# A change to a kernel

A Trainium2 kernel in raw Bass. Each change is traced through the code before it is run; then its result is given, and at the end why.

## The inputs

From the reference program:

~~~python
D_MODEL = 1024
BATCH = 1
SEQ = 1024
DEPTH = 1
DEC_BATCH = 1
DEC_SEQ = 64
PAST_LEN = 512
CHUNK = 64
D_A = 512
D_B = 512
CONV_A = 31
CONV_B = 3
D_FF = 2816
CONV_F = 3
D_IN = 2 * D_A + 3 * D_B + 2 * D_MODEL
RMS_EPS = 1e-6
LN_EPS = 1e-5
kernel_name = "gated_parallel_conv_streaming_encoder"
_drawn_inputs = setup_inputs
def setup_inputs(seed: int = 0) -> dict:
    key = jax.random.key(seed)
    ks = jax.random.split(key, 24)
    f32 = jnp.float32
    nrm = lambda k, shape, s: jax.random.normal(k, shape, f32) * s
    return {
        "x_prompt": nrm(ks[0], (BATCH, SEQ, D_MODEL), 1.0),
        "x_sample": nrm(ks[1], (DEC_BATCH, DEC_SEQ, D_MODEL), 1.0),
        "cache_conv_a": nrm(ks[2], (DEPTH, DEC_BATCH, CONV_A - 1, D_A), 0.5),
        "cache_conv_b": nrm(ks[3], (DEPTH, DEC_BATCH, CONV_B - 1, D_B), 0.5),
        "cache_ffn_conv": nrm(ks[4], (DEPTH, DEC_BATCH, CONV_F - 1, D_FF), 0.5),
        "norm1_g": 1.0 + nrm(ks[5], (DEPTH, D_MODEL), 0.02),
        "w_in": nrm(ks[6], (DEPTH, D_MODEL, D_IN), D_MODEL ** -0.5),
        "b_gate": nrm(ks[7], (DEPTH, 2 * D_MODEL), 0.02),
        "dw_a": nrm(ks[8], (DEPTH, CONV_A, D_A), CONV_A ** -0.5),
        "b_dw_a": nrm(ks[9], (DEPTH, D_A), 0.02),
        "ln_a_g": 1.0 + nrm(ks[10], (DEPTH, D_A), 0.02),
        "ln_a_b": nrm(ks[11], (DEPTH, D_A), 0.02),
        "w_a_out": nrm(ks[12], (DEPTH, D_A, D_MODEL), D_A ** -0.5),
        "dw_b": nrm(ks[13], (DEPTH, CONV_B, D_B), CONV_B ** -0.5),
        "w_b_out": nrm(ks[14], (DEPTH, D_B, D_MODEL), D_B ** -0.5),
        "w_o": nrm(ks[15], (DEPTH, D_MODEL, D_MODEL), D_MODEL ** -0.5),
        "norm2_g": 1.0 + nrm(ks[16], (DEPTH, D_MODEL), 0.02),
        "w_up": nrm(ks[17], (DEPTH, D_MODEL, 2 * D_FF), D_MODEL ** -0.5),
        "dw_f": nrm(ks[18], (DEPTH, CONV_F, D_FF), CONV_F ** -0.5),
        "w_down": nrm(ks[19], (DEPTH, D_FF, D_MODEL), D_FF ** -0.5),
        "final_g": 1.0 + nrm(ks[20], (D_MODEL,), 0.02),
    }
def setup_inputs(seed=0):
    import zlib
    import numpy as np
    out = dict(_drawn_inputs(seed))
    spreads = {}
    factors = {'b_gate': 8.0,
     'b_dw_a': 4.783,
     'ln_a_g': 7.39,
     'ln_a_b': 8.0,
     'norm2_g': 2.858,
     'final_g': 8.677,
     'cache_conv_b': 3.299}
    for name, (base, spread) in spreads.items():
        noise = np.random.default_rng([zlib.crc32(name.encode()), seed]).standard_normal(out[name].shape)
        drawn = base * np.exp(spread * noise) if base else spread * noise
        out[name] = __import__('jax').numpy.asarray(drawn.astype(out[name].dtype))
    for name, factor in factors.items():
        out[name] = (out[name] * factor).astype(out[name].dtype)
    return out
~~~

## The kernel

This version passes the check below. Parts that the changes do not touch are left out, as marked.

~~~python
from contextlib import ExitStack
import concourse.bass as bass
from concourse import mybir
F32 = mybir.dt.float32
F32R = mybir.dt.float32r
ALU = mybir.AluOpType
ACT = mybir.ActivationFunctionType
P = 128
CHUNKS = 3
def streaming_encoder(nc: bass.Bass, ins, outs):
    D = ins["x_prompt"].shape[2]
    NP = ins["x_prompt"].shape[1]
    NS = ins["x_sample"].shape[1]
    TAPS_A, DA = ins["dw_a"].shape[1:]
    TAPS_B, DB = ins["dw_b"].shape[1:]
    TAPS_F, DF = ins["dw_f"].shape[1:]
    RMS_EPS, LN_EPS = 1e-6, 1e-5
    KD, KA, KB, KF = D // P, DA // P, DB // P, DF // P
    HA, H = TAPS_A - 1, TAPS_B - 1
    assert TAPS_F == TAPS_B == 3 and KA == KB == 4 and KD == 8 and KF % 2 == 0
    P0 = 2 * H
    S0 = P0 + NP
    W = S0 + NS
    CW = W // CHUNKS
    assert CW * CHUNKS == W and CW % 2 == 0 and CW <= 512
    UW = 2 * HA + NP + NS
    CVW = UW - HA
    US = 2 * HA + NP
    CS = HA + NP
    TILES = [(0, r, P, P0 + r) for r in range(0, NP, P)] + [(1, 0, NS, S0)]
    NT = len(TILES)
    SW = NT * P
    T3 = NT // CHUNKS
# ... lines 34 to 39 stand in the diff
    N_P2 = N_P1 + 2 * KD
    N_WO = N_P2 + 2 * KD
    N_F = N_WO + KD
    G = KF // 2
    X_A, Y_A = 0, NT // 2
    X_B, Y_B = X_A + KA, Y_A + KA
    X_P1, Y_P1 = X_B + 3 * KB // 2, Y_B + 3 * KB // 2
    X_P2, Y_P2 = X_P1 + KD, Y_P1 + KD
    X_WO, Y_WO = X_P2 + KD, Y_P2 + KD
    X_F0, Y_F0 = X_WO + KD // 2, Y_WO + KD // 2
    X_F1, Y_F1 = X_F0 + 2, Y_F0 + 2
    X_DL = X_F1 + 2 * (G - 1)
    S_COLS = (NT + 1) // 2
    S_MEAN = S_COLS + 1
# ... lines 54 to 61 left out
    HN, MH, MW = (W - P0) // 2, KD // 2, KD // 2 * P
# ... lines 63 to 65 left out
    ND = len(DOWN)
# ... lines 67 to 80 left out
        pack_rows.append(sum(r for _, r in pack))
        assert pack_rows[-1] <= P and n % 2 == 0
        for name, rows in pack:
            C[name] = n
            n += rows
    NC = n
# ... lines 87 to 97 left out
    h_hi, h_at = place("h_hi", [P, KD, W], F32R)
    h_lo, _ = place("h_lo", [P, KD, W], F32R)
    cols, _ = place("cols", [P, NC], F32)
    ident, _ = place("ident", [P, P], F32)
    ones, _ = place("ones", [P, P], F32)
    state, _ = place("state", [P, 2 * H * (KB + KF) + 2 * HA * KA], F32)
    state_rows, _ = place("state_rows", [P, 4, P], F32)
    stats, _ = place("stats", [P, 64], F32)
    q_hi, q_at = place("q_hi", [P, KA, W], F32R)
    q_lo, _ = place("q_lo", [P, KA, W], F32R)
    mid, mid_at = place("mid", [P, KD * W], F32)
    res, _ = place("res", [P, KD * W], F32)
    w_raw, w_raw_at = place("w_raw", [P, 2, KD * P], F32)
    w_hi, _ = place("w_hi", [P, 2, KD * P], F32R)
    w_lo, w_lo_at = place("w_lo", [P, 2, KD * P], F32R)
    t0, _ = place("t0", [P, W], F32)
    t1, _ = place("t1", [P, W], F32)
    xr, _ = place("xr", [P, 3 * D], F32)
    U_AT = KD * W - KA * UW
    u_in = mid[:, U_AT:].rearrange("p (c n) -> p c n", c=KA)
    merged = mid[:, :].rearrange("p (c n) -> p c n", c=KD)
    XHAT = 4
    assert XHAT * D <= U_AT
    out_rows, _ = place("out_rows", [P, NT, D], F32, h_at)
    cv = res[:, 0:KA * CVW].rearrange("p (c n) -> p c n", c=KA)
    EA = KA * CVW
    EB = EA + CVW
    EC = EB + SW
# ... lines 126 to 132 stand in the diff
    diag = xr[:, SW:2 * SW]
    sq2 = xr[:, 0:SW]
    here = [q_at]
    def stack(name, shape, dtype, over=None):
        size = 4
        for n in shape[1:]:
            size *= n
        offset = here[0]
        if over is None:
            here[0] += -(-size // 32) * 32
            assert here[0] <= nc.sbuf_usable_end
        else:
            offset = over
        return nc.alloc_sbuf_tensor_at(name, shape, dtype, offset=offset), offset
    qk, qk_at = stack("qk", [P, 2, W], F32)
    qk_lo, _ = stack("qk_lo", [P, 2, W], F32R, qk_at)
    qt, qt_at = stack("qt", [P, 3, HN], F32)
    qt_lo, _ = stack("qt_lo", [P, 3, HN], F32R, qt_at)
    qb_hi, qb_at = stack("qb_hi", [P, 7, HN], F32R)
    sum7, _ = stack("sum7", [P, MH, HN], F32)
    wk, wk_at = stack("wk", [P, 4, MW], F32)
    wk_lo, _ = stack("wk_lo", [P, 4, MW], F32R, wk_at)
    ws, ws_at = stack("ws", [P, 3, MW], F32)
    ws_lo, _ = stack("ws_lo", [P, 3, MW], F32R, ws_at)
    wb_hi, wb_at = stack("wb_hi", [P, 7, MW], F32R)
    assert here[0] <= mid_at + 4 * KD * W
    wf_lo, _ = stack("wf_lo", [P, 2, KD * P], F32R, w_raw_at)
    here[0] = w_lo_at
    tf0, _ = stack("tf0", [P, W], F32)
    tf1, _ = stack("tf1", [P, W], F32)
    rb2_t, _ = stack("rb2", [P, W], F32)
    sum1, _ = stack("sum1", [P, MH, HN], F32)
    sum6, _ = stack("sum6", [P, MH, HN], F32)
    qf_hi, _ = stack("qf_hi", [P, 2, W], F32R, qk_at)
    qf_lo, _ = stack("qf_lo", [P, 2, W], F32R, qb_at)
    ac_t, _ = stack("ac", [P, W], F32, qt_at)
    wd_hi, _ = stack("wd_hi", [P, 2, D], F32R, wb_at)
    gf_t, _ = stack("gf_row", [P, D], F32, ws_at)
    sq_out, _ = stack("sq_out", [P, D], F32, h_at + 4 * NT * D)
    rb2, sl, ac, gf_row = rb2_t[:, :], tf1[:, :], ac_t[:, :], gf_t[:, :]
    wd_raw = wk[:, :, :].rearrange("p b c -> p (b c)")
    ss, ms, rs = stats[:, 0:NT], stats[:, NT:2 * NT], stats[:, 2 * NT:3 * NT]
    m9, r9 = stats[:, 3 * NT:4 * NT], stats[:, 4 * NT:5 * NT]
    half = stats[:, 5 * NT:6 * NT]
    ST_B = 2 * HA * KA
    ST_F = ST_B + 2 * H * KB
    def every(ap, first, count, step, k):
        return ap[:, first:first + count * step].rearrange("p (r c) -> p r c", c=step)[:, :, bass.ds(k, 1)]
    def col(name, k):
        return cols[:, bass.ds(C[name] + k, 1)]
    with ExitStack() as ctx:
        XYS = ctx.enter_context(nc.psum_tensor("XYS", [P, 2 * CHUNKS + 2, 512], F32))
        X, Y, S = XYS[:, 0:CHUNKS, :], XYS[:, CHUNKS:2 * CHUNKS, :], XYS[:, 2 * CHUNKS:, :]
        S_flat = S[:, :, :].rearrange("p b n -> p (b n)")
        def sem(name):
            return ctx.enter_context(nc.semaphore(name))
# ... lines 189 to 194 stand in the diff
        x_out, y_out, s_out = sem("x_out"), sem("y_out"), sem("s_out")
        unit_done, down_done, s_full, xt_done = sem("unit_done"), sem("down_done"), sem("s_full"), sem("xt_done")
        whi_done, wlo_done = sem("whi_done"), sem("wlo_done")
        wdhi_done, wdlo_done, ws_done = sem("wdhi_done"), sem("wdlo_done"), sem("ws_done")
        qt_done, qbhi_done, qblo_done = sem("qt_done"), sem("qbhi_done"), sem("qblo_done")
        sums_zero, down_added, block_done = sem("sums_zero"), sem("down_added"), sem("block_done")
        hhi_done, hlo_done = sem("hhi_done"), sem("hlo_done")
        qhi_done, qlo_done = sem("qhi_done"), sem("qlo_done")
        const_done, mean_done, rs_done, pads_done = sem("const_done"), sem("mean_done"), sem("rs_done"), sem("pads_done")
        warm = sem("warm")
        ss_done, sq_done, silu_done, state_done = sem("ss_done"), sem("sq_done"), sem("silu_done"), sem("state_done")
        xhat_done, hist_done, u_part, tap_done = sem("xhat_done"), sem("hist_done"), sem("u_part"), sem("tap_done")
        b_step, ln_step, prod_done, stat_step = sem("b_step"), sem("ln_step"), sem("prod_done"), sem("stat_step")
        f_step, y_done = sem("f_step"), sem("y_done")
        wo_part, added_part = sem("wo_part"), sem("added_part")
        value_part, ac_part, qhi_part, qlo_part = sem("value_part"), sem("ac_part"), sem("qhi_part"), sem("qlo_part")
        last_added = sem("last_added")
        def last_wo(c):
            return (wo_part, c + 1) if c < CHUNKS - 1 else (unit_done, N_F)
        def last_wo_added(c):
            return (added_part, c + 1) if c < CHUNKS - 1 else (y_out, Y_F0)
        LAST_BANKS = 4
        TURN_BEFORE = [(1, 1), (1, 3), (1, 7), (2, 1), (2, 4), (2, 6)]
        JOIN_AFTER = [(0, 2), (0, 5)]
        NORM_AFTER = [(1, 4), (1, 6), (2, 2), (2, 4)]
        def rows3(ap):
            return ap.rearrange("p (c n) -> p c n", c=CHUNKS)
        def bank(b):
            return b[:, :, 0:CW]
# ... lines 224 to 232 stand in the diff
        w_in_cols = ins["w_in"].rearrange("l (k p) c -> p (l k) c", p=P)
        w_a_cols = ins["w_a_out"].rearrange("l (k p) c -> p (l k) c", p=P)
        w_b_cols = ins["w_b_out"].rearrange("l (k p) c -> p (l k) c", p=P)
        w_o_cols = ins["w_o"].rearrange("l (k p) c -> p (l k) c", p=P)
        w_up_cols = ins["w_up"].rearrange("l (k p) c -> p (l k) c", p=P)
        w_down_rows = ins["w_down"].rearrange("l (g k p) c -> (l g) p k c", p=P, k=2)
        x_rows = [ins["x_prompt"].rearrange("b s d -> (b s) d"), ins["x_sample"].rearrange("b s d -> (b s) d")]
        y_rows = [outs["y_prompt"].rearrange("b s d -> (b s) d"), outs["y_sample"].rearrange("b s d -> (b s) d")]
        AG, AV = DA, 0
        BG, BC, BV = 2 * DA, 2 * DA + DB, 2 * DA + 2 * DB
        GA = 2 * DA + 3 * DB
        GB = GA + D
        block = ctx.enter_context(nc.Block())
        @block.sync
        def _(sp):
            def x_load(t):
                g, r, rows, _ = TILES[t]
                if t >= 3:
                    sp.wait_ge(xhat_done, t - 2)
                    sp.wait_ge(ss_done, t - 2)
                sp.dma_start(x_slot[t % 3][0:rows, :], x_rows[g][r:r + rows, :]).then_inc(x_in[t % 3], 16)
            def load(src, c, n0, per=0, i=0, first=False):
                s, k = n0 % 2, src.shape[1]
                if not first:
                    n = n0 + per * i
                    sp.wait_ge(wlo_done, n - 1)
# ... lines 259 to 265 stand in the diff
            x_load(3)
            load(w_in_cols, AV, 1, first=True)
            for t in range(4, NT):
                x_load(t)
            for k, pack in enumerate(PACKS):
                r = 0
                for name, rows in pack:
                    src = ins[name]
                    dims = " ".join("abcd"[:len(src.shape) - 1])
                    src = src.rearrange(f"{dims} (k p) -> ({dims} k) p", p=P)
                    sp.dma_start(packs[r:r + rows, k, :], src).then_inc(params_in, 16)
                    r += rows
            with sp.Fori(2, KA + 1) as j:
                load(w_in_cols, AG - P + P * j, N_A - 2, 2, j)
                load(w_in_cols, AV - P + P * j, N_A - 1, 2, j)
            with sp.Fori(0, KB // 2) as b:
# ... lines 282 to 285 left out
            for n0, gate, proj in ((N_P1, GB, w_b_cols), (N_P2, GA, w_a_cols)):
                with sp.Fori(1, KD // 2 + 1) as i:
# ... lines 288 to 294 left out
            def load_up(c, n0, i=0, in_place=True):
                s = n0 % 2
                if in_place:
                    sp.wait_ge(unit_done, n0 - 1 + 4 * i)
                else:
                    sp.wait_ge(wlo_done, n0 - 1)
# ... lines 301 to 309 left out
            sp.wait_ge(hlo_done, KD)
            load_down(0)
            load_up(DF + P, N_F + 3)
            with sp.Fori(1, G) as i:
# ... lines 314 to 316 left out
                sp.wait_ge(down_done, ND * i)
                load_down(i)
                load_up(DF + 2 * P * i + P, N_F + 3, i)
            sp.dma_start(gf_row, ins["final_g"].rearrange("(a d) -> a d", a=1).to_broadcast([P, D])).then_inc(gf_in, 16)
            n_out = 0
            sp.wait_ge(s_out, S_STATE + 1)
            for s, group in enumerate(("p", "s")):
                sp.dma_start(outs[f"new_conv_a_{group}"].rearrange("l b r (c p) -> (l b r c) p", p=P),
                             state_rows[0:HA * KA, s, :]).then_inc(stored, 16)
                sp.dma_start(outs[f"new_conv_b_{group}"].rearrange("l b r (c p) -> (l b r c) p", p=P),
                             state_rows[s * H * KB:(s + 1) * H * KB, 2, :]).then_inc(stored, 16)
            sp.wait_ge(s_out, S_FST + 1)
# ... lines 329 to 331 left out
            for t, (g, r, rows, _) in enumerate(TILES):
                sp.wait_ge(y_done, t + 1)
                sp.dma_start(y_rows[g][r:r + rows, :], out_rows[0:rows, t, :]).then_inc(stored, 16)
            sp.wait_ge(stored, 16 * (6 + NT))
        @block.gpsimd
        def _(pool):
            pool.memset(ident[:, :], 0.0).then_inc(const_done, 1)
            pool.wait_ge(const_done, 1)
            pool.affine_select(out=ident[:, :], in_=ident[:, :], compare_op=ALU.not_equal, fill=1.0, base=0,
                               pattern=[[-1, P]], channel_multiplier=1).then_inc(const_done, 1)
            pool.memset(half, -0.5).then_inc(const_done, 1)
            pool.memset(ones[:, :], 1.0).then_inc(const_done, 1)
            for part in (h_hi, h_lo):
                pool.memset(part[:, :, 0:P0].bitcast(F32), 0.0).then_inc(const_done, 1)
            for part in (q_hi, q_lo):
                pool.memset(part[:, :, 0:P0].bitcast(F32), 0.0).then_inc(const_done, 1)
            pool.memset(u_in[:, :, 0:HA - P0], 0.0).then_inc(const_done, 1)
            def rms_of_rows(t, rows, base):
                pool.wait_ge(ss_done, base + t + 1)
                pool.tensor_scalar(ms[0:rows, t:t + 1], ss[0:rows, t:t + 1], 1.0 / D, RMS_EPS,
                                   ALU.mult, ALU.add).then_inc(mean_done, 1)
                pool.wait_ge(mean_done, base + t + 1)
# ... lines 354 to 359 left out
            pool.wait_ge(s_out, S_VAR + 1)
            pool.tensor_tensor(r9, m9, half, ALU.pow).then_inc(rs_done, 1)
            pool.wait_ge(qlo_done, KB + 2 * KA)
            pool.memset(stream[:, :, 0:P0], 0.0).then_inc(pads_done, 1)
            pool.wait_ge(s_full, S_XT + NT - SKIP)
            pool.memset(sq2, 0.0).then_inc(stat_step, 1)
            pool.wait_ge(s_out, S_MS + 1)
# ... lines 367 to 369 left out
            pool.wait_ge(s_out, S_R2 + 2)
            for total in (sum1, sum6):
                pool.memset(total[:, :, :], 0.0).then_inc(sums_zero, 1)
            for t, (_, _, rows, _) in enumerate(TILES):
                pool.wait_ge(ss_done, NT + t + 1)
                pool.tensor_scalar(ms[0:rows, t:t + 1], ss[0:rows, t:t + 1], 1.0 / D, RMS_EPS,
                                   ALU.mult, ALU.add).then_inc(mean_done, 1)
# ... lines 377 to 380 left out
        def _(pe):
            def products(dst, w_at, a, cols, k, first, last):
                hi, lo = a
                for p, (w, act) in enumerate(((w_at[0], hi), (w_at[0], lo), (w_at[1], hi))):
                    done = pe.matmul(dst, w, act[:, k, cols[0]:cols[1]], start=(first and p == 0), stop=(last and p == 2))
                return done
            def unit_weights(slot, k, lo=w_lo):
                return w_hi[:, slot, k * P:(k + 1) * P], lo[:, slot, k * P:(k + 1) * P]
            def third(c):
                return (P0 if c == 0 else c * CW), (c + 1) * CW
            def chunk(b, c, slot, k_tiles, hi, lo, before=None, cuts=None, pads=False, w_low=w_lo):
                cols = third(c) if cuts is None else (cuts[c], cuts[c + 1])
                if pads:
                    cols = (c * CW, cols[1])
                start = cols[0] - (c * CW if cuts is None else cuts[c])
                for k in range(k_tiles):
                    if before:
                        before(k)
                    last = products(b[:, c, start:start + cols[1] - cols[0]], unit_weights(slot, k, w_low), (hi, lo),
                                    cols, k, k == 0, k == k_tiles - 1)
                return last
            def unit(n0, per, i, free, uses, k_tiles, hi, lo, hooks=(), before=None, part=None, cuts=None, w_low=w_lo,
                     order=range(CHUNKS)):
                slot = n0 % 2
                b = (X, Y)[slot]
                pe.wait_ge(wlo_done, n0 + 1 + per * i)
                pe.wait_ge(free, uses)
                for c in order:
                    last = chunk(b, c, slot, k_tiles, hi, lo, before and before(c), cuts, w_low=w_low)
                    if c == order[-1]:
                        last.then_inc(unit_done, 1)
                    elif part:
                        last.then_inc(part, 1)
                    if c < len(hooks) and hooks[c]:
                        hooks[c]()
            def turn_params():
                pe.wait_ge(params_in, 16 * sum(len(p) for p in PACKS))
                pe.wait_ge(s_out, S_COLS)
                for k, rows in enumerate(pack_rows):
                    last = pe.transpose(S[:, 0, pack_at[k]:pack_at[k] + rows], packs[0:rows, k, :],
                                        ident[0:rows, 0:rows])
                last.then_inc(s_full, 1)
# ... lines 423 to 433 stand in the diff
            def turned(t):
# ... lines 435 to 461 stand in the diff
                unit(N_A + 1, 2, j, y_out, Y_A + j, KD, h_hi, h_lo)
            with pe.Fori(0, KB // 2) as b:
                unit(N_B, 6, b, x_out, X_B + 3 * b, KD, h_hi, h_lo)
                unit(N_B + 1, 6, b, y_out, Y_B + 3 * b, KD, h_hi, h_lo)
                unit(N_B + 2, 6, b, x_out, X_B + 1 + 3 * b, KD, h_hi, h_lo)
                unit(N_B + 3, 6, b, y_out, Y_B + 1 + 3 * b, KD, h_hi, h_lo)
                unit(N_B + 4, 6, b, x_out, X_B + 2 + 3 * b, KD, h_hi, h_lo)
                unit(N_B + 5, 6, b, y_out, Y_B + 2 + 3 * b, KD, h_hi, h_lo)
            def row_of(src, part):
                def run():
                    if part == 0:
                        for c in range(2):
                            last = pe.matmul(S[:, c, :], ones[:, :], src[:, c * 512:(c + 1) * 512], start=True, stop=True)
                    else:
                        last = pe.matmul(S[:, 0, 0:SW - 1024], ones[:, :], src[:, 1024:SW], start=True, stop=True)
                    last.then_inc(s_full, 1)
                return run
            def mean_row(part):
                def run():
# ... lines 481 to 483 left out
                    pe.wait_ge(s_out, S_MEAN + part)
                    row_of(e_b, part)()
                return run
            def sum_columns(src):
                for t in range(NT):
                    last = pe.matmul(S[:, 0, t:t + 1], src[:, t * P:(t + 1) * P], ones[:, 0:1], start=True, stop=True)
                last.then_inc(s_full, 1)
            def ln_columns():
                pe.wait_ge(ln_step, 10)
                pe.wait_ge(s_out, S_VAR)
                sum_columns(e_b)
            def ln_row(part):
                def run():
                    if part == 0:
                        pe.wait_ge(ln_step, 11)
                    pe.wait_ge(s_out, S_LNR + part)
# ... lines 500 to 511 left out
            def turn_residual(t, use, loads, s):
                rows = TILES[t][2] if isinstance(t, int) else P
                pe.wait_ge(xr_in[s], 16 * loads)
                pe.wait_ge(s_out, use)
                for k in range(KD):
                    last = pe.transpose(S[:, k // 4, (k % 4) * P:(k % 4) * P + rows],
                                        xr[0:rows, s * D + k * P:s * D + (k + 1) * P], ident[0:rows, 0:rows])
                last.then_inc(s_full, 1)
# ... lines 520 to 524 left out
            pe.wait_ge(x_out, X_WO)
            for k in range(KD):
                pe.wait_ge(hlo_done, k + 1)
                for c in range(CHUNKS):
                    last = products(X[:, c, third(c)[0] - c * CW:CW], unit_weights(0, k), (h_hi, h_lo), third(c), k,
                                    k == 0, k == KD - 1)
            last.then_inc(unit_done, 1)
# ... lines 532 to 541 left out
            pe.wait_ge(s_out, S_STATE)
            for s in range(2):
                pe.transpose(S[0:HA * KA, 0, s * P:(s + 1) * P], state[:, s * HA * KA:(s + 1) * HA * KA], ident[:, :])
            pe.transpose(S[0:2 * H * KB, 0, 2 * P:3 * P], state[:, ST_B:ST_F], ident[:, :]).then_inc(s_full, 1)
            def ffn_in(c):
                return lambda k: pe.wait_ge(hlo_done, KD + KD * c + k + 1)
            def rms_columns():
                pe.wait_ge(stat_step, 1 + KD)
                pe.wait_ge(s_out, S_MS)
                sum_columns(sq2)
            def rms_row(part):
                def run():
                    if part == 0:
                        pe.wait_ge(stat_step, KD + 2)
                    pe.wait_ge(s_out, S_R2 + part)
# ... lines 557 to 568 left out
            def block_product(idx, m, j):
# ... lines 570 to 572 left out
                for c in range(2):
# ... lines 574 to 577 left out
                    last = pe.matmul(dst, w_low[:, w_k, rows], qb_hi[:, q_h, a:b], start=False, stop=True)
                last.then_inc(down_done, 1)
            def down(group, x_use, y_use):
# ... lines 581 to 583 left out
                pe.wait_ge(s_out, S_R2 + 2)
                for idx, (m, j) in enumerate(DOWN):
                    if idx == 2:
                        pe.wait_ge(x_out, x_use)
# ... lines 588 to 590 left out
            def ffn_units(i, **value_unit):
# ... lines 592 to 595 left out
                unit(N_F + 1, 4, i, y_out, yb, KD, h_hi, h_lo, w_low=wf_lo, order=(1, 2, 0),
                     before=lambda c: (lambda k: pe.wait_ge(down_added, ND * i)) if c == 0 else None)
# ... lines 598 to 603 left out
            pe.wait_ge(s_out, S_FST)
            pe.transpose(S[0:2 * H * KF, 0, 0:P], state[:, ST_F:], ident[:, :]).then_inc(s_full, 1)
            def turn_output(t):
                _, _, rows, c0 = TILES[t]
                b, first_bank = OUT_BANKS[t]
                if t == 0:
                    pe.wait_ge(s_out, S_END)
# ... lines 611 to 613 left out
                for k in range(KD):
# ... lines 615 to 618 left out
                    last = pe.transpose(b[0:rows, first_bank + k // 4, (k % 4) * P:(k % 4 + 1) * P],
                                        stream[:, k, c0:c0 + rows], ident[:, :])
                last.then_inc(xt_done, 1)
            pe.wait_ge(wdlo_done, 2 * (G - 1) + 1)
            pe.wait_ge(qlo_done, Q_F + 1)
            for c in range(CHUNKS):
                pe.wait_ge(qlo_part, c + 1)
                for m in range(KD):
# ... lines 627 to 631 left out
                    elif j < CHUNKS:
                        pe.wait_ge(x_out, X_DL)
                    for k in range(2):
                        last = products((X, Y)[j % LAST_BANKS // CHUNKS][:, j % LAST_BANKS % CHUNKS, 0:CUT_LEN[c]],
                                        down_weights(k, m), (qf_hi, qf_lo), (CUTS[c], CUTS[c + 1]), k, k == 0, k == 1)
                    last.then_inc(down_done, 1)
# ... lines 638 to 640 left out
        def _(act):
            act.wait_ge(const_done, 3)
            act.activation(state_rows[:, 0, 0:NT], half, ACT.Square).then_inc(warm, 1)
            def split_hi(n0, per=0, i=0, k_tiles=KD, first=False):
                s = n0 % 2
                act.wait_ge(w_in[s], 16 * (n0 // 2 + 1) + 16 * (per // 2) * i)
                if not first:
                    act.wait_ge(unit_done, n0 - 1 + per * i)
                act.activation(w_hi[:, s, 0:k_tiles * P], w_raw[:, s, 0:k_tiles * P], ACT.Copy).then_inc(whi_done, 1)
            def square_rows(t):
                rows = TILES[t][2]
                act.wait_ge(x_in[t % 3], 16 * (t // 3 + 1))
                if t:
                    act.wait_ge(ss_done, t)
                act.activation(t1[0:rows, 0:D], x_slot[t % 3][0:rows, :], ACT.Square,
                               accum_out=ss[0:rows, t:t + 1]).then_inc(ss_done, 1)
# ... lines 657 to 685 stand in the diff
                split_hi(N_A + 3, 2, j)
            act.wait_ge(y_out, Y_A + KA)
            for s, c0 in enumerate((HA + NP - HA, UW - HA)):
                act.activation(state[:, s * HA * KA:(s + 1) * HA * KA].rearrange("p (r c) -> p c r", c=KA),
                               u_in[:, :, c0:c0 + HA], ACT.Copy).then_inc(state_done, 1)
            with act.Fori(0, KB // 2) as b:
                for u in range(2):
                    bk, out = ((X, x_out), (Y, y_out))[u]
                    nb = N_B + 3 * u
                    split_hi(nb + 2, 6, b)
                    act.wait_ge(*((x_out, X_B + 3 * b), (y_out, Y_B + 3 * b + 1))[u])
                    act.wait_ge(unit_done, nb + 1 + 6 * b)
                    act.activation(rows3(t0[:, :]), bank(bk), ACT.Copy).then_inc(out, 1)
                    split_hi(nb + 3, 6, b)
                    split_hi(nb + 4, 6, b, k_tiles=KD)
                    use = (X_B + 3 * b + 2, Y_B + 3 * b + 3)[u]
                    act.wait_ge((x_out, y_out)[u], use)
                    act.activation(q_hi[:, bass.ds(2 * b + u, 1), P0:W], t1[:, P0:W].rearrange("p (a n) -> p a n", a=1),
                                   ACT.Copy).then_inc(qhi_done, 1)
            def mix_gates(n0, gate, i, temps_free):
                for u in range(2):
                    split_hi(n0 + 2 + u, 4, i, k_tiles=KB)
# ... lines 708 to 713 left out
            def b_free(i):
                def run(u):
                    act.wait_ge((x_out, y_out)[u], (X_P1, Y_P1)[u] + 2 * i)
# ... lines 717 to 723 left out
            def copy_row(dst, n, part, scale=1.0, width=CVW):
                act.wait_ge(s_full, n + 1 + part - SKIP)
                lo, hi = (0, 1024) if part == 0 else (1024, width)
                act.activation(dst[:, lo:hi], S_flat[:, 0:hi - lo], ACT.Copy, scale=scale).then_inc(s_out, 1)
# ... lines 728 to 744 left out
            act.wait_ge(unit_done, N_P2)
# ... lines 746 to 749 left out
            for c in range(KA):
                act.wait_ge(silu_done, c + 1)
                for a, b, n in ((0, P0, NP), (CS, S0, NS)):
                    act.activation(q_hi[:, c, b:b + n], cv[:, c, a:a + n], ACT.Copy).then_inc(qhi_done, 1)
            def a_free(i):
                def run(u):
                    act.wait_ge(wlo_done, N_P2 + 3 + 4 * i)
                    act.wait_ge((x_out, y_out)[u], (X_P2, Y_P2)[u] + 2 * i)
                return run
            def load_x(t, s, turned_before):
                act.wait_ge(s_full, turned_before)
                act.dma_start(xr[:, s * D:(s + 1) * D], x_rows[0][bass.ds(t * P, P), :]).then_inc(xr_in[s], 16)
            def residual(t, c0, rows, use):
                act.wait_ge(s_full, use + 1 - SKIP)
                act.wait_ge(qlo_done, KB + 2 * KA)
                act.activation(stream[:, :, bass.ds(c0, rows)],
                               S[:, :, :].rearrange("p b (k n) -> p (b k) n", n=P)[:, :, 0:rows],
                               ACT.Copy).then_inc(s_out, 1)
            def merged_hi(k):
                act.wait_ge(prod_done, k + 1)
                act.activation(h_hi[:, k, :], merged[:, k, :], ACT.Copy).then_inc(hhi_done, 1)
# ... lines 771 to 786 left out
            act.dma_start(xr[0:NS, 0:D], x_rows[1][0:NS, :]).then_inc(xr_in[0], 16)
            residual(NT - 1, S0, NS, S_XT + NT - 1)
            def square_stream(i, u):
                act.wait_ge((x_out, y_out)[u], (X_WO, Y_WO)[u] + i + 1)
                act.activation((t0, t1)[u][:, :], res[:, bass.ds((2 * i + u) * W, W)], ACT.Square).then_inc(sq_done, 1)
# ... lines 792 to 797 left out
            for c in range(CHUNKS):
                act.wait_ge(*last_wo(c))
                for k in range(KD):
                    if k == KD - 1:
                        act.wait_ge(*last_wo_added(c))
                    act.activation(h_hi[:, k, c * CW:(c + 1) * CW], stream[:, k, c * CW:(c + 1) * CW], ACT.Copy,
                                   scale=col("norm2_g", k)).then_inc(hhi_done, 1)
# ... lines 805 to 807 left out
            act.activation(state_rows[0:HA * KA, 0:2, :].rearrange("p a n -> p (a n)"), S[0:HA * KA, 0, 0:2 * P],
                           ACT.Copy).then_inc(state_done, 1)
            act.activation(state_rows[0:2 * H * KB, 2, :], S[0:2 * H * KB, 0, 2 * P:3 * P], ACT.Copy).then_inc(s_out, 1)
# ... lines 811 to 813 left out
            def ffn_hi(use):
                act.wait_ge(y_out, use)
                act.activation(qf_hi[:, 0, :], ac, ACT.Copy).then_inc(qhi_done, 1)
            def split_down():
                act.wait_ge(wd_in, 16 * G)
                act.wait_ge(down_done, ND * (G - 1))
                act.activation(wd_hi[:, :, :].rearrange("p k c -> p (k c)"), wd_raw, ACT.Copy).then_inc(wdhi_done, 1)
            def down_blocks_hi(g):
                act.wait_ge(ws_done, 4 * g + 4)
                act.activation(wb_hi[:, 0:4, :], wk[:, :, :], ACT.Copy).then_inc(wdhi_done, 1)
                act.activation(wb_hi[:, 4:7, :], ws[:, :, :], ACT.Copy).then_inc(wdhi_done, 1)
            def value_hi(g, u, use):
                act.wait_ge(y_out, use)
                if u == 0:
                    act.activation(qb_hi[:, 0, :], qk[:, 0, P0:P0 + HN], ACT.Copy).then_inc(qbhi_done, 1)
                    act.wait_ge(qt_done, 4 * g + 1)
                    act.activation(qb_hi[:, 4, :], qt[:, 0, :], ACT.Copy).then_inc(qbhi_done, 1)
                else:
                    act.activation(qb_hi[:, 2:4, :].rearrange("p b n -> p (b n)"), qk[:, 1, P0:W],
                                   ACT.Copy).then_inc(qbhi_done, 1)
                    act.wait_ge(qt_done, 4 * g + 2)
                    act.activation(qb_hi[:, 1, :], qk[:, 0, P0 + HN:W], ACT.Copy).then_inc(qbhi_done, 1)
                    act.wait_ge(qt_done, 4 * g + 4)
                    act.activation(qb_hi[:, 5:7, :], qt[:, 1:3, :], ACT.Copy).then_inc(qbhi_done, 1)
# ... lines 838 to 867 left out
            for c in range(CHUNKS):
                act.wait_ge(ac_part, c + 1)
                act.activation(qf_hi[:, 1, CUTS[c]:CUTS[c + 1]], ac[:, CUTS[c]:CUTS[c + 1]], ACT.Copy).then_inc(qhi_part, 1)
            act.wait_ge(s_full, S_FST + 1 - SKIP)
            act.activation(state_rows[0:2 * H * KF, 3, :], S[0:2 * H * KF, 0, 0:P], ACT.Copy).then_inc(s_out, 1)
            for t, (_, _, rows, _) in enumerate(TILES):
                act.wait_ge(xt_done, NT + t + 1)
                act.wait_ge(ss_done, NT + t)
                act.activation(sq_out[0:rows, :], output_banks(t), ACT.Square,
                               accum_out=ss[0:rows, t:t + 1]).then_inc(ss_done, 1)
        @block.vector
        def _(dve):
            def sub(out, full, hi, done):
                dve.tensor_tensor(out, full, hi.bitcast(F32), ALU.subtract).then_inc(done, 1)
            def split_lo(n0, per=0, i=0, k_tiles=KD, lo=w_lo):
                s, n = n0 % 2, k_tiles * P
                dve.wait_ge(whi_done, n0 + 1 + per * i)
                sub(lo[:, s, 0:n], w_raw[:, s, 0:n], w_hi[:, s, 0:n], wlo_done)
            def normalise(t):
                rows = TILES[t][2]
                dve.wait_ge(rs_done, t + 1)
# ... lines 889 to 915 stand in the diff
                            cols[:, C["cache_conv_a"]:C["cache_conv_a"] + HA * KA].rearrange("p (r c) -> p c r", c=KA)
                            ).then_inc(hist_done, 1)
            dve.memset(res[:, EB:EB + P0], 0.0).then_inc(hist_done, 1)
            def first_tap(c):
                dve.wait_ge(hist_done, 2)
                dve.tensor_scalar(res[:, bass.ds(c * CVW, CVW)], mid[:, bass.ds(U_AT + c * UW, CVW)],
                                  col("dw_a", c), col("b_dw_a", c), ALU.mult, ALU.add).then_inc(tap_done, 1)
            def tap(c, k):
                dve.wait_ge(tap_done, c * TAPS_A + k)
                dst = res[:, bass.ds(c * CVW, CVW)]
                dve.scalar_tensor_tensor(dst, mid[:, bass.ds(U_AT + c * UW + k, CVW)], col("dw_a", k * KA + c), dst,
                                         ALU.mult, ALU.add).then_inc(tap_done, 1)
            def glu(j):
                dve.wait_ge(x_out, X_A + j + 1)
                dve.wait_ge(unit_done, N_A + 2 * j + 2)
                base = U_AT + j * UW + HA - P0
                cut = (CHUNKS - 1) * CW
                end = S0 - cut
                dve.tensor_tensor(mid[:, bass.ds(base, cut)].rearrange("p (c n) -> p c n", c=CHUNKS - 1),
                                  Y[:, 0:CHUNKS - 1, 0:CW],
                                  t0[:, 0:cut].rearrange("p (c n) -> p c n", c=CHUNKS - 1), ALU.mult).then_inc(u_part, 1)
                dve.tensor_tensor(mid[:, bass.ds(base + cut, end)], Y[:, CHUNKS - 1, 0:end], t0[:, cut:cut + end],
# ... lines 938 to 945 stand in the diff
            per = (TAPS_A - 1) // (KA - 1)
            with dve.Fori(1, KA) as j:
                for r in range(per // 2):
                    tap(0, 1 - per + r + per * j)
                split_lo(N_A + 2, 2, j)
                for r in range(per // 2, per):
                    tap(0, 1 - per + r + per * j)
                glu(j)
                split_lo(N_A + 3, 2, j)
            def mixer_b(b, u, taps):
                nb, c = N_B + 3 * u, 2 * b + u
                val, val_out, gate, gate_out = ((Y, y_out, X, x_out), (X, x_out, Y, y_out))[u]
                c_out, c_use = ((x_out, X_B + 3 * b + 1), (y_out, Y_B + 3 * b + 2))[u]
                v_use = (Y_B + 3 * b + 1, X_B + 3 * b + 3)[u]
                step = B_STEPS * u + 2 * B_STEPS * b
                split_lo(nb + 2, 6, b)
                taps(3 * u)
                dve.wait_ge(c_out, c_use)
                dve.wait_ge(unit_done, nb + 2 + 6 * b)
                dve.tensor_tensor(rows3(bw_in), bank(val), rows3(t0[:, :]), ALU.mult).then_inc(val_out, 1)
                split_lo(nb + 3, 6, b)
# ... lines 967 to 971 left out
                def conv(a, b, done):
                    out = v_row[:, a:b]
                    dve.tensor_scalar(out, bw_in[:, a - H:b - H], col("dw_b", c), None, ALU.mult).then_inc(b_step, 1)
                    for k in range(1, TAPS_B):
                        dve.wait_ge(b_step, done + k)
                        dve.scalar_tensor_tensor(out, bw_in[:, a - H + k:b - H + k], col("dw_b", k * KB + c), out,
                                                 ALU.mult, ALU.add).then_inc(b_step, 1)
                conv(P0, W, step + 1)
                dve.wait_ge(b_step, step + 1 + TAPS_B)
                dve.tensor_copy(bw_in[:, S0 - H:S0].rearrange("p (r a) -> p r a", a=1),
                                every(cols, C["cache_conv_b"], H, KB, c)).then_inc(b_step, 1)
# ... lines 983 to 987 left out
                dve.wait_ge(unit_done, nb + 3 + 6 * b)
                dve.tensor_tensor(rows3(t1[:, :]), bank(gate), rows3(v_row), ALU.mult).then_inc(gate_out, 1)
# ... lines 990 to 993 left out
            dve.wait_ge(y_out, Y_A + KA)
# ... lines 995 to 1002 left out
            def merge_b(u, i, n):
                bk, out = ((X, x_out), (Y, y_out))[u]
                dve.wait_ge(unit_done, n + 1)
                dve.wait_ge(out, (X_P1, Y_P1)[u] + 1 + 2 * i)
                dve.tensor_tensor(mid[:, bass.ds((2 * i + u) * W, W)].rearrange("p (c n) -> p c n", c=CHUNKS),
                                  bank(bk), rows3((t0, t1)[u][:, :]), ALU.mult).then_inc(out, 1)
# ... lines 1009 to 1025 left out
            dve.wait_ge(s_out, S_MEAN + 2)
# ... lines 1027 to 1035 left out
            def moments(use, n, eps):
                dve.wait_ge(s_full, use + 1 - SKIP)
                dve.tensor_scalar(m9, S[:, 0, 0:NT], 1.0 / n, eps, ALU.mult, ALU.add).then_inc(s_out, 1)
            def diagonals(done, count):
                dve.wait_ge(rs_done, count)
                dve.tensor_tensor(diag.rearrange("p (t n) -> p t n", t=NT),
                                  ident[:, :].rearrange("p (a n) -> p a n", a=1).to_broadcast([P, NT, P]),
                                  r9.rearrange("p (t a) -> p t a", a=1).to_broadcast([P, NT, P]),
                                  ALU.mult).then_inc(done, 1)
# ... lines 1045 to 1050 left out
            dve.wait_ge(s_out, S_LNR + 2)
            for c in range(KA):
                dve.tensor_tensor(cv[:, c, :], cv[:, c, :], e_c[:, 0:CVW], ALU.mult).then_inc(ln_step, 1)
# ... lines 1054 to 1290 left out
_INS = ["x_prompt", "x_sample", "cache_conv_a", "cache_conv_b", "cache_ffn_conv", "norm1_g", "w_in", "b_gate",
# ... lines 1292 to 1295 left out
def kernel(**inputs):
# ... lines 1297 to 1306 left out
        depth, batch, rows, width = inputs[f"cache_{name}"].shape
        shapes[f"new_{name}_p"] = (depth, inputs["x_prompt"].shape[0], rows, width)
        shapes[f"new_{name}_s"] = (depth, batch, rows, width)
    ins = {n: nc.dram_tensor(f"in_{n}", arrays[f"in_{n}"].shape, F32, kind="ExternalInput").ap() for n in _INS}
# ... lines 1311 to 1314 left out
~~~

## The check

Each version is built for the chip and then run in the instruction-level simulator with its race detector on. The run must end, and the outputs must be finite and agree with the reference within bounds. A version can fail by a data race, a semaphore race, a deadlock, NaN or inf, wrong values, a read of memory that it has not written, or a refusal by the build. The simulator fills memory that was never written with NaN and refuses most reads of bytes that still belong to an earlier tile.

## Change 1, to the kernel above

~~~diff
--- before.py
+++ after.py
@@ -34,6 +34,9 @@
     CUTS = [P0] + [P0 + T3 * P * c for c in range(1, CHUNKS)] + [W]
     CUT_LEN = [b - a for a, b in zip(CUTS, CUTS[1:])]
     assert T3 * CHUNKS == NT and 256 <= min(CUT_LEN) and max(CUT_LEN) <= 512
+    FIRST = [0, P0 + 2 * P, P0 + 5 * P, W]
+    FIRST_NEED = [1, 4, 8]
+    assert NT == 9 and W - FIRST[2] <= 512
     N_A = 0
     N_B = N_A + 2 * KA
     N_P1 = N_B + 3 * KB
@@ -126,7 +129,7 @@
     bw_in, v_row, e_b, e_c = res[:, EA:EA + W], res[:, EB:EB + W], res[:, EB:EB + SW], res[:, EC:EC + SW]
     assert EC + SW <= KD * W and SW >= CVW
     packs = res[:, 0:4 * P].rearrange("p (k n) -> p k n", k=4)
-    g1_row = res[:, EB:EB + D]
+    g1_row, g1_one = res[:, EB:EB + D], res[0:1, EB + D:EB + 2 * D]
     stream = res[:, :].rearrange("p (c n) -> p c n", c=KD)
     x_slot = [xr[:, s * D:(s + 1) * D] for s in range(3)]
     sq = [xr[:, 0:CVW], xr[:, SW:SW + CVW]]
@@ -189,6 +192,7 @@
         x_in = [sem(f"x_in{s}") for s in range(3)]
         xr_in = [sem(f"xr_in{s}") for s in range(2)]
         params_in, g1_in, gf_in = sem("params_in"), sem("g1_in"), sem("gf_in")
+        g1_full, g1_done = sem("g1_full"), sem("g1_done")
         w_in = [sem("w_in0"), sem("w_in1")]
         wd_in = sem("wd_in")
         stored = sem("stored")
@@ -224,9 +228,13 @@
         B_STEPS = 8
         F_STEPS = 9
         OUT_BANKS = [((S, 0), (Y, 1))[t % 2] for t in range(NT - T3)] + [(X, 0), (S, 0), (Y, 1)]
+        TURN_IN = [(2 * CHUNKS, 2 * CHUNKS + 1), (CHUNKS - 1, 2 * CHUNKS - 1)]
         def input_banks(t, rows):
-            b = Y[:, 1:3, :] if t % 2 else S[:, :, :]
-            return b.rearrange("p b (k n) -> p (b k) n", n=P)[:, :, 0:rows]
+            a, b = TURN_IN[t % 2]
+            return XYS[:, a:b + 1:b - a, :].rearrange("p b (k n) -> p b k n", n=P)[:, :, :, 0:rows]
+        def input_columns(h, c0, rows):
+            return h[:, :, c0:c0 + rows].rearrange("p (b k) n -> p b k n", b=2)
+        g1_bank = X[:, 0:2, :].rearrange("p b n -> p (b n)")
         def output_banks(t):
             b, first_bank = OUT_BANKS[t]
             return b[0:TILES[t][2], first_bank:first_bank + 2, :].rearrange("p b n -> p (b n)")
@@ -259,7 +267,7 @@
                 sp.dma_start(w_raw[:, s, 0:k * P].rearrange("p (k c) -> p k c", k=k),
                              src[:, :, bass.ds(c, P)]).then_inc(w_in[s], 16)
             x_load(0)
-            sp.dma_start(g1_row, ins["norm1_g"][0:1, :].to_broadcast([P, D])).then_inc(g1_in, 16)
+            sp.dma_start(g1_one, ins["norm1_g"][0:1, :]).then_inc(g1_in, 16)
             x_load(1)
             x_load(2)
             load(w_in_cols, AG, 0, first=True)
@@ -423,11 +431,10 @@
             def turn_input(t):
                 rows = TILES[t][2]
                 pe.wait_ge(xhat_done, t + 1)
-                b, first_bank, free = (Y, 1, y_out) if t % 2 else (S, 0, s_out)
                 if t >= 2:
-                    pe.wait_ge(free, t // 2)
+                    pe.wait_ge((s_out, y_out)[t % 2], t // 2)
                 for k in range(KD):
-                    last = pe.transpose(b[:, first_bank + k // 4, (k % 4) * P:(k % 4) * P + rows],
+                    last = pe.transpose(XYS[:, TURN_IN[t % 2][k // 4], (k % 4) * P:(k % 4) * P + rows],
                                         mid[0:rows, (t % XHAT) * D + k * P:(t % XHAT) * D + (k + 1) * P],
                                         ident[0:rows, 0:rows])
                 last.then_inc(xt_done, 1)
@@ -435,27 +442,37 @@
                 pe.wait_ge(s_out, 1 + t // 2)
                 if t:
                     pe.wait_ge(y_out, (t + 1) // 2)
-            need = [max(t for t, tile in enumerate(TILES) if tile[3] < (c + 1) * CW) for c in range(CHUNKS)]
-            turns = {(0, 0, 4): [3], (1, 0, 0): [4], (1, 0, 4): [5], (0, 1, 0): [6], (0, 1, 2): [7], (0, 1, 6): [8]}
-            assert need == [2, 5, 8] and NT == 9
+            turns = {(0, 0, 4): [2], (1, 0, 3): [3], (1, 0, 6): [4], (0, 1, 0): [5], (0, 1, 5): [6], (1, 1, 0): [7],
+                     (1, 1, 4): [8]}
             def piece(n, c):
                 def before(k):
                     if k == 0:
-                        turned(need[c])
+                        turned(FIRST_NEED[c])
                     for t in turns.get((n, c, k), ()):
                         turn_input(t)
-                return chunk((X, Y)[n], c, n, KD, h_hi, h_lo, before, pads=True)
+                return chunk((X, Y)[n], c, n, KD, h_hi, h_lo, before, cuts=FIRST)
+            def fill(count):
+                for _ in range(count):
+                    pe.transpose(S[:, 0, 0:P], ident[:, :], ident[:, :])
+            pe.wait_ge(const_done, 4)
+            fill(6)
+            pe.wait_ge(g1_in, 16)
+            for c in range(2):
+                last = pe.matmul(X[:, c, :], ones[0:1, :], g1_one[:, c * 512:(c + 1) * 512], start=True, stop=True)
+            last.then_inc(g1_full, 1)
+            fill(8)
+            turn_input(0)
+            turn_input(1)
             pe.wait_ge(const_done, 9)
-            for t in range(need[0] + 1):
-                turn_input(t)
+            pe.wait_ge(g1_done, 1)
             pe.wait_ge(wlo_done, 1)
             piece(0, 0)
             pe.wait_ge(wlo_done, 2)
             piece(1, 0)
             piece(0, 1)
+            piece(1, 1)
             piece(0, 2).then_inc(unit_done, 1)
             turn_params()
-            piece(1, 1)
             piece(1, 2).then_inc(unit_done, 1)
             with pe.Fori(1, KA) as j:
                 unit(N_A, 2, j, x_out, X_A + j, KD, h_hi, h_lo)
@@ -657,29 +674,34 @@
             def input_hi(t):
                 _, _, rows, c0 = TILES[t]
                 act.wait_ge(xt_done, t + 1)
-                act.activation(h_hi[:, :, c0:c0 + rows], input_banks(t, rows), ACT.Copy).then_inc(hhi_done, 1)
+                act.activation(input_columns(h_hi, c0, rows), input_banks(t, rows), ACT.Copy).then_inc(hhi_done, 1)
             square_rows(0)
             square_rows(1)
+            act.wait_ge(g1_full, 1)
+            act.activation(g1_row, g1_bank, ACT.Copy).then_inc(g1_done, 1)
             input_hi(0)
-            square_rows(2)
             split_hi(0, first=True)
             input_hi(1)
+            square_rows(2)
             square_rows(3)
-            input_hi(2)
-            square_rows(4)
             split_hi(1, first=True)
-            square_rows(5)
-            input_hi(3)
-            for t in range(4, NT):
+            for t in range(2, NT):
+                input_hi(t)
                 if t + 2 < NT:
                     square_rows(t + 2)
-                input_hi(t)
             act.wait_ge(s_full, 1)
             act.activation(cols[:, :], S[:, 0, 0:NC], ACT.Copy).then_inc(s_out, 1)
             def sigmoid(b, dst, bias, n, out):
                 act.wait_ge(unit_done, n + 1)
                 act.activation(rows3(dst), bank(b), ACT.Sigmoid, bias=bias).then_inc(out, 1)
-            with act.Fori(0, KA) as j:
+            split_hi(N_A + 2)
+            act.wait_ge(y_out, Y_A)
+            act.wait_ge(unit_done, N_A + 1)
+            for a, b, c in zip(FIRST, FIRST[1:], range(CHUNKS)):
+                gated = act.activation(t0[:, a:b], X[:, c, 0:b - a], ACT.Sigmoid)
+            gated.then_inc(x_out, 1)
+            split_hi(N_A + 3)
+            with act.Fori(1, KA) as j:
                 split_hi(N_A + 2, 2, j)
                 act.wait_ge(y_out, Y_A + j)
                 sigmoid(X, t0[:, :], 0.0, N_A + 2 * j, x_out)
@@ -889,27 +911,26 @@
                 if t >= XHAT:
                     dve.wait_ge(xt_done, t - XHAT + 1)
                 dve.scalar_tensor_tensor(mid[0:rows, (t % XHAT) * D:(t % XHAT + 1) * D], x_slot[t % 3][0:rows, :],
-                                         rs[0:rows, t:t + 1], g1_row[0:rows, :], ALU.mult,
+                                         rs[0:rows, t:t + 1], (g1_bank if t < 2 else g1_row)[0:rows, :], ALU.mult,
                                          ALU.mult).then_inc(xhat_done, 1)
             def input_lo(t):
                 _, _, rows, c0 = TILES[t]
                 dve.wait_ge(hhi_done, t + 1)
-                sub(h_lo[:, :, c0:c0 + rows], input_banks(t, rows), h_hi[:, :, c0:c0 + rows], y_out if t % 2 else s_out)
-            dve.wait_ge(g1_in, 16)
+                sub(input_columns(h_lo, c0, rows), input_banks(t, rows), input_columns(h_hi, c0, rows),
+                    y_out if t % 2 else s_out)
+            dve.wait_ge(g1_full, 1)
             normalise(0)
             normalise(1)
             input_lo(0)
+            split_lo(0)
+            input_lo(1)
+            dve.wait_ge(g1_done, 1)
             normalise(2)
-            input_lo(1)
-            split_lo(0)
-            input_lo(2)
-            normalise(3)
-            normalise(4)
             split_lo(1)
             for t in range(3, NT):
-                input_lo(t)
-                if t + 2 < NT:
-                    normalise(t + 2)
+                normalise(t)
+                input_lo(t - 1)
+            input_lo(NT - 1)
             dve.wait_ge(const_done, 9)
             dve.wait_ge(s_out, S_COLS + 1)
             dve.tensor_copy(u_in[:, :, US - HA:US],
@@ -938,8 +959,17 @@
                                   ALU.mult).then_inc(u_part, 1)
                 dve.tensor_tensor(mid[:, bass.ds(U_AT + j * UW + US, NS)], Y[:, CHUNKS - 1, CW - NS:CW], t0[:, S0:W],
                                   ALU.mult).then_inc(y_out, 1)
+            def first_glu():
+                dve.wait_ge(x_out, X_A + 1)
+                dve.wait_ge(unit_done, N_A + 2)
+                base = U_AT + HA - P0
+                for a, b, c in zip(FIRST, FIRST[1:], range(CHUNKS)):
+                    b = min(b, S0)
+                    dve.tensor_tensor(mid[:, base + a:base + b], Y[:, c, 0:b - a], t0[:, a:b], ALU.mult).then_inc(u_part, 1)
+                dve.tensor_tensor(mid[:, U_AT + US:U_AT + US + NS], Y[:, CHUNKS - 1, S0 - FIRST[2]:W - FIRST[2]],
+                                  t0[:, S0:W], ALU.mult).then_inc(y_out, 1)
             split_lo(N_A + 2)
-            glu(0)
+            first_glu()
             split_lo(N_A + 3)
             dve.wait_ge(y_out, Y_A + 1)
             first_tap(0)
~~~

### Trace

1. Hunks in order.
 - Constants: `FIRST = [0, 260, 644, 1092]`, `FIRST_NEED = [1, 4, 8]`.
 - `g1_one = res[0:1, EB + D:EB + 2 * D]`.
 - Semaphores `g1_full`, `g1_done`.
 - `TURN_IN`: even tiles use PSUM banks 6, 7; odd tiles use banks 2, 5. `g1_bank` is banks 0, 1.
 - sp: norm1_g is loaded as one row, not broadcast.
 - pe: new turn banks, `fill`, two K=1 matmuls, new turn schedule, piece (1,1) moved before (0,2).
 - act: copy of `g1_bank` to `g1_row`, reordered squares and splits, first sigmoid peeled.
 - dve: `g1_bank` for t < 2, new order, `first_glu`.

2. Sizes. W=1092, S0=1028, CW=364, NT=9. The FIRST lengths are 260, 384 and 448, each at most 512. Tiles 0 and 1 end at column 260, tile 4 ends at 644, tile 8 at 1092, so the needs 1, 4, 8 are right. EB = 4472+1118 = 5590; `g1_row` is 5590..6614 and `g1_one` is 6614..7638, inside 8736 and clear of `packs` (0..512). `v_row` reaches 6682 and overlaps `g1_one`, but mixer B writes it after `unit_done` waits that follow the PE read.

3. Are the first PE reads initialised? `const_done` 4 comes after ident's memset and select, `half` and `ones`. `fill` reads ident; the g1 matmul reads `ones[0:1, :]` and, after `pe.wait_ge(g1_in, 16)`, `g1_one`. The pads need counts 5 and 6, and `pe.wait_ge(const_done, 9)` precedes piece (0,0). Closed. `fill` writes bank 6 before turn 0 on the same engine and nobody reads it.

4. Product of the g1 matmul: a [1,128] column of ones times [1,512] gives norm1_g on every partition, one bank per matmul. `g1_bank` is then the one PSUM tensor input of `scalar_tensor_tensor`; `x_slot` is SBUF. Legal.

5. Who reads banks 0 and 1 after `g1_full`? ACT: `act.wait_ge(g1_full, 1)` then `act.activation(g1_row, g1_bank, ACT.Copy).then_inc(g1_done, 1)`. DVE: `dve.wait_ge(g1_full, 1)`, `normalise(0)`, `normalise(1)`, both reading `g1_bank`. DVE waits for `g1_done` only before `normalise(2)`. ACT does not wait for `xhat_done` before the copy. `normalise(0)` also waits `rs_done` 1, which follows ACT's `square_rows(0)`; `normalise(1)` follows `square_rows(1)`. Both squares stand before the copy, so neither wait orders the copy against the DVE reads. ACT can start the copy right after `square_rows(1)`, just when `normalise(0)` or `normalise(1)` runs over the same 1024 columns and all 128 partitions.

6. Does read against read matter? The Trainium skill's PSUM page says two different engines on one bank and 32-partition quadrant at once raise PSUM_COLLISION, ScalarE read with VectorE read included, and colliding readers mostly get wrong data. The order of neither pair is set by a semaphore, so this is an unordered bank conflict. In the printed code other shared banks are handed over: `input_lo` waits `hhi_done` after ACT's read.

7. Could PE overwrite the banks too early? `pe.wait_ge(g1_done, 1)` covers ACT; `turn_input(1)` waits `xhat_done` 2, covering both DVE reads. Closed.

8. Turns and deadlock. Turns 0 and 1 need xhat 1, 2. Piece (0,0) needs s_out 1, y_out 1 and wlo 1, supplied by `input_lo(0)`, `split_lo(0)`, `input_lo(1)`. Turn 2 needs xhat 3, from `square_rows(2)` after `input_hi(1)`. Piece (1,0) needs wlo 2, after `square_rows(3)`; `x_load(3)` waits only xhat 1. Turn 3 needs xhat 4. Turn 4 needs xhat 5 and s_out 2: `input_lo(2)` precedes `normalise(4)`, and turn 2 is done. Piece (0,1) needs s_out 3, y_out 2: tiles 4 and 3. Turns 5, 6, 7, 8 need y_out 2, s_out 3, y_out 3, s_out 4, each from a tile already turned. Piece (0,2) needs s_out 5, y_out 4. No cycle.

9. Banks during the turns. Pieces (0,0), (1,0), (0,1), (1,1) write banks 0, 3, 1, 4; turns use 6, 7 or 2, 5. Pieces (0,2) and (1,2) write 2 and 5 after `turned(8)`. The strided slice 2:6:3 names only banks 2 and 5. The three free dimensions b, k, n match on all operands.

10. Does `mid` survive? Tile t ≥ 4 waits xt_done t-3 before overwriting its slot. The four slots end at 4096, below U_AT = 4144.

11. Peeled gate. ACT waits y_out 4 and unit_done 1 and writes t0 in three pieces, the last with `gated.then_inc(x_out, 1)`; the skill's tensor page calls the ACT queue strict FIFO, so the first two are finished before it. `first_glu` waits x_out 1 and unit_done 2. Destinations start at U_AT+26; the third piece is 644..1028 from Y bank 5 columns 0..384, and the sample takes 384..448 to U_AT+1084. Right. `u_part` gains one more increment; no printed line waits on it, and any wait on it in omitted lines cannot be judged.

12. Weighing. Values, counts and order hold elsewhere. The finding is step 5: ACT's copy of `g1_bank` and DVE's first two `normalise` reads share banks 0 and 1 with no ordering, right at the start. The forecast is a data race as a PSUM bank conflict. What remains uncertain is whether the detector counts two reads.

Verdict before the run: it fails with a data race (chance of passing: 42 in 100).

### Result

The version failed with a data race.

~~~text
PsumBankConflict: PSUM bank conflict (core 0): DVE READ(XYS) and the earlier Activation READ(XYS) both use PSUM bank 0, partitions 0-31, and nothing orders them: the earlier instruction is Activation instruction #4 and engine DVE is only synchronized with Activation instructions through #2.
Prior Instruction I-4470 : ACT Activation wait:S[g1_full]>=1 out=[dt.float32@res_60_set+5590:[[8736, 128], [1, 1024]]] in=[dt.float32@XYS_set:[[4096, 128], [1, 1024]], 0, 1, 0] func=ActivationFunctionType.Copy  update:S[g1_done]++1
Current Instruction I-5169 : DVE TensorScalarPtr wait:S[rs_done]>=1 out=[dt.float32@mid_59_set:[[8736, 128], [1, 1024]]] in=[dt.float32@xr_66_set:[[3072, 128], [1, 1024]], dt.float32@stats_56_set+18:[[64, 128], [1, 1]], dt.float32@XYS_set:[[4096, 128], [1, 1024]]] op0=AluOpType.mult reverse0=False op1=AluOpType.mult reverse1=False apply_transpose=False is_tensor_scalar_addr=False is_scalar_tensor_tensor=True is_tensor_tensor_scan=False negate_second_output=False  update:S[xhat_done]++1
~~~

## Trying a fix

Step 5: the copy of `g1_bank` is Activation #4, and `normalise(0)` waits only `rs_done` 1, hence #2, `square_rows(0)`. Making ACT wait for `xhat_done` 2 orders both DVE reads before the copy and keeps the early PSUM reads.

~~~diff
--- before.py
+++ after.py
@@ -679,4 +679,5 @@
             square_rows(1)
             act.wait_ge(g1_full, 1)
+            act.wait_ge(xhat_done, 2)
             act.activation(g1_row, g1_bank, ACT.Copy).then_inc(g1_done, 1)
             input_hi(0)
~~~

Both DVE reads now finish before ACT reads banks 0 and 1. They need only `g1_full` and the two squares already issued, so no cycle forms. The third `xhat_done` increment follows `g1_done`, hence the new wait. The first conflict may have hidden another fault: the peeled sigmoid leaves two ACT writes to `t0` without an increment, relying on queue order, and omitted lines may count `u_part`. A pass is more likely than not. Chance of passing: 77 in 100.

The patched version passed the check.

The pass confirms that the two DVE reads and the copy were the only fault the check found; the patched version was not run on a chip. The two reads need more than the patch text names: each `normalise` also waits for `rs_done`, which the Pool engine raises after the squares in lines left out here; the pass bears out that the new wait closes no cycle through them. The patch cures it and keeps `g1_bank`. As the copy stands before `input_hi(0)`, that call, which needs only turn 0, now also waits behind `normalise(1)`. The copy could instead follow `input_hi(1)`, whose `xt_done` 2 implies `xhat_done` 2; that place was not tested.

## Why change 1 failed

The deciding rule is on the Trainium skill's PSUM page and the check enforces it: ScalarE and VectorE may not access one bank and 32-partition quadrant together, reads included. That page reports an error and mostly wrong data for colliding readers, so a chip would be harmed when the two overlap (not run). Before the change `g1_row` came by broadcast DMA into SBUF, so these readers shared no PSUM bank.

The trace in hindsight. The forecast was right and by the true cause. Step 5 decided it. The `normalise(1)` read was as unordered as the one that the message names, and the patched version orders both.

One step has a false phrase. Step 8 says "`x_load(3)` waits only xhat 1"; the code also has `sp.wait_ge(ss_done, t - 2)`, so it waits for `ss_done` 1 too. The absence of a cycle stands, since `square_rows(0)` supplies it.

The failing run settles the doubt of step 12: the detector counts two reads. The pass of the patched version bears out the later turns of step 8 and the peeled gate of step 11, and shows that the extra `u_part` increment does no harm under the check.

To carry over. When a value that two engines read moves from SBUF into PSUM, check each pair of readers on different engines for a semaphore that orders them, since two reads of one bank and quadrant that nothing orders are a conflict. Trace which instruction each wait really proves finished.
